# A change to a kernel

A Trainium2 kernel in raw Bass. Each change is traced through the code before it is run; then its result is given, and at the end why.

## The inputs

From the reference program:

~~~python
D_MODEL = 1024
BATCH = 1
SEQ = 1024
DEPTH = 1
DEC_BATCH = 8
DEC_SEQ = 1
PAST_LEN = 8192
PAGE_SIZE = 128
CONV_WIDTH = 3
CONV_A_WIDTH = D_MODEL // 2
SSM_WIDTH = D_MODEL // 2
SSM_GROUP = 16
SSM_GROUPS = SSM_WIDTH // SSM_GROUP
SSM_STATE = 64
D_FF = 2816
PLE_DIM = 256
NORM_EPS = 1e-6
DT_MIN = 1e-3
DT_MAX = 1e-1
IN_PROJ_WIDTH = 3 * CONV_A_WIDTH + SSM_WIDTH + 2 * D_MODEL
SPLITS = (CONV_A_WIDTH, 2 * CONV_A_WIDTH, 3 * CONV_A_WIDTH,
          3 * CONV_A_WIDTH + SSM_WIDTH, 3 * CONV_A_WIDTH + SSM_WIDTH + D_MODEL)
kernel_name = "hybrid_shortconv_s5_convffn_step"
~~~

The reference program's inputs, by name, type and shape:

~~~text
x_prompt: float32 [1, 1024, 1024]
x_sample: float32 [8, 1, 1024]
p_prompt: float32 [1, 1, 1024, 256]
p_sample: float32 [1, 8, 1, 256]
state_conv_a: float32 [1, 8, 2, 512]
state_ssm_re: float32 [1, 8, 32, 64]
state_ssm_im: float32 [1, 8, 32, 64]
state_ffn_conv: float32 [1, 8, 2, 2816]
norm_mix: float32 [1, 1024]
w_in: float32 [1, 1024, 4096]
conv_a_w: float32 [1, 3, 512]
conv_a_b: float32 [1, 512]
w_out_a: float32 [1, 512, 1024]
log_dt: float32 [1, 32]
lam_re: float32 [1, 32, 64]
lam_im: float32 [1, 32, 64]
b_re: float32 [1, 32, 64, 16]
b_im: float32 [1, 32, 64, 16]
c_re: float32 [1, 32, 16, 64]
c_im: float32 [1, 32, 16, 64]
d_skip: float32 [1, 512]
w_glu_a: float32 [1, 512, 1024]
w_glu_b: float32 [1, 512, 1024]
w_o: float32 [1, 1024, 1024]
norm_ffn: float32 [1, 1024]
w_up: float32 [1, 1024, 5632]
ffn_conv_w: float32 [1, 3, 2816]
ffn_conv_b: float32 [1, 2816]
w_down: float32 [1, 2816, 1024]
norm_ple: float32 [1, 1024]
w_ple_gate: float32 [1, 1024, 1024]
w_ple: float32 [1, 256, 1024]
norm_final: float32 [1024]
~~~

## The kernel

This version passes the check below. Parts that the changes do not touch are left out, as marked.

~~~python
import math
from contextlib import ExitStack
import concourse.bass as bass
from concourse import mybir
F32 = mybir.dt.float32
F32R = mybir.dt.float32r
I32 = mybir.dt.int32
ALU = mybir.AluOpType
ACT = mybir.ActivationFunctionType
P = 128
D = 1024
SEQ = 1024
NB = 8
T = SEQ + NB
NCH = 3
TN = T // NCH
DT = D // P
CA = D // 2
CT = CA // P
# ... lines 20 to 28 left out
NJ = G // 2
HG = 16
NS = 64
CH = 8
NC = SEQ // CH
NBLK = NC // CH
UC = NC + NB
UW = NC + 2 * NB
# ... lines 37 to 40 left out
COEF = 2 * (CH + 1)
NPOW1 = COEF + 2
# ... lines 43 to 46 left out
NPOW = A_BLOCK(3, 1) + 1
K_MIX, K_FFN, K_PLE, K_CAW, K_CAB, K_DSK, K_FW, K_FB = 0, 8, 16, 24, 36, 40, 44, 110
NK1, NK2 = 44, 88
IN_H, IN_B, IN_C, IN_U, IN_GA, IN_GS = 0, 4, 8, 12, 16, 24
N_U, N_P2, G_P2 = 0, 4, 4
N_P3, G_P3 = 16, 16
# ... lines 53 to 57 left out
N_DOWN_END = N_END + 3
N_P7, G_P7 = N_DOWN_END + DT, G_END + 3
N_PW0, N_G1 = N_P7 + 1, N_P7 + 2
# ... lines 61 to 68 stand in the diff
def M_IN(q):
    return M_G + 4 + 4 * q
def M_YO(q):
    return M_IN(CT) + 4 * q
# ... lines 73 to 84 left out
        self.eng, self.sem, self.n, self.i, self.per = eng, sem, 0, None, 0
    def link(self, ins):
        ins.then_inc(self.sem, 1)
        self.n += 1
        self.eng.wait_ge(self.sem, self.n if self.i is None else self.i * self.per + self.n)
# ... lines 90 to 95 left out
def decoder_step(nc, a, out):
    ctx = ExitStack()
    with ctx:
        def sem(name):
            return ctx.enter_context(nc.semaphore(name))
        base = (nc.sbuf_base + 31) // 32 * 32
        TB4 = 4 * T
        A0 = base
        B0 = A0 + 16 * TB4
        C0 = B0 + 8 * TB4
        D0 = C0 + 8 * TB4
        E0 = D0 + 8 * TB4
        def at(name, shape, off, dt=F32):
            return nc.alloc_sbuf_tensor_at(name, shape, dt, offset=off)
        XH = at("XH", [P, DT * T], A0, F32R)
        XL = at("XL", [P, DT * T], A0 + 8 * TB4, F32R)
# ... lines 112 to 119 left out
        XN = at("XN", [P, DT, D], B0)
        W1T = at("W1T", [P, 2, NJ, CH * HG], B0)
        MT = at("MT", [P, NJ * (CH + 1) * HG], B0 + 16384)
        BB = at("BB", [P, 2, NJ, HG], B0 + 16384 + 9216)
        MTP = at("MTP", [P, NJ // 2 * (CH + 1) * HG], B0 + 16384 + 9216 + 2048)
# ... lines 125 to 130 left out
        SST = at("SST", [NB + 1, 2 * NJ * P], B0)
        AP = at("AP", [NJ, NPOW, P], C0)
        tiny0 = C0 + NPOW * 512
        LAM = at("LAM", [NJ, 2, P], tiny0)
        LDT = at("LDT", [NJ, 2], tiny0 + 1024)
# ... lines 136 to 140 left out
        KF = at("KF", [NJ, 2, P], tiny0 + 3136)
        CS = at("CS", [NJ, 2, P], tiny0 + 4160)
        Q1 = at("Q1", [NJ, 4, P], tiny0 + 5184)
        Q2 = at("Q2", [NJ, 4, P], tiny0 + 7232)
        W1 = at("W1", [P, 2, NJ, P], C0)
# ... lines 146 to 153 left out
        PHW = at("PHW", [P, 2 * D], C0 + 24576, F32R)
        PLW = at("PLW", [P, 2 * D], C0 + 16384, F32R)
        OST = at("OST", [NB + 2, CA + FF], C0)
        XT = at("XT", [P, DT * T], D0)
# ... lines 158 to 164 stand in the diff
        YST = at("YST", [P, 2, 2, UC], D0 + 27776 + 4 * NPOW * NJ)
        YGH = at("YGH", [P, CT * T], D0, F32R)
        YGL = at("YGL", [P, CT * T], D0 + CT * TB4, F32R)
# ... lines 168 to 171 left out
        WH = at("WH", [P, 2 * D], W0 + 8192, F32R)
        WL = at("WL", [P, 2 * D], W0 + 16384, F32R)
        T0 = W0 + 24576
        TA = at("TA", [P, T], T0)
        TBf = at("TB", [P, T], T0 + TB4)
# ... lines 177 to 183 stand in the diff
        IDN = at("IDN", [P, P], k0)
        ONES = at("ONES", [P, P], k0 + 512)
        KV = at("KV", [P, NK1 + NK2], k0 + 1024)
        CB = at("CB", [P, CT + FT, 2 * NB], k0 + 1024 + 544)
# ... lines 188 to 192 left out
        SSQ = at("SSQ", [P, 2, 16], k0 + 5440 + 1024)
        EP = at("EP", [P, 1], k0 + 6464 + 128)
        TSC = at("TSC", [P, 8], T0)
        SSC = at("SSC", [P, 4], k0 + 6592 + 32)
# ... lines 197 to 200 left out
        w2scr = nc.dram_tensor("w2scr", [P, 2, NJ, P], F32, kind="Internal").ap()
        sscr = nc.dram_tensor("sscr", [CT, P, 4, 2, UC], F32, kind="Internal").ap()
        s_idn = sem("s_idn")
        s_lam = sem("s_lam")
# ... lines 205 to 207 left out
        s_cn = sem("s_cn")
        s_bn = sem("s_bn")
        s_x = [sem(f"s_x{k}") for k in range(len(XSTEPS))]
        s_md = sem("s_md")
        s_mf = sem("s_mf")
# ... lines 213 to 220 left out
        s_xe = [sem("s_xe0"), sem("s_xe1")]
        s_xh1 = sem("s_xh1")
        s_xl1 = sem("s_xl1")
# ... lines 224 to 233 left out
        s_xsp = sem("s_xsp")
        s_xr = [sem("s_xr0"), sem("s_xr1")]
        s_ang = sem("s_ang")
        s_sin = sem("s_sin")
        s_pow = sem("s_pow")
        s_w1t = sem("s_w1t")
        s_w2 = sem("s_w2")
        s_bbp = sem("s_bbp")
        s_z = sem("s_z")
        s_to = sem("s_to")
        s_us = [sem(f"s_us{q}") for q in range(CT)]
        s_ul = [sem(f"s_ul{q}") for q in range(CT)]
        s_uz = sem("s_uz")
        s_scan = sem("s_scan")
        s_w2s = sem("s_w2s")
        s_wc = sem("s_wc")
        s_sst = sem("s_sst")
        s_sc = [sem(f"s_sc{q}") for q in range(CT)]
# ... lines 252 to 267 left out
        s_fb = sem("s_fb")
        s_fc = sem("s_fc")
        s_ge = sem("s_ge")
# ... lines 271 to 276 stand in the diff
        s_p = sem("s_p")
        s_ph = sem("s_ph")
        s_sp = sem("s_sp")
# ... lines 280 to 290 left out
        def bank(k):
            return PS[:, 6 + k % 2, :]
# ... lines 293 to 299 left out
        def power_rows(eng, link, o, v, js, n, tmp, sign, between=()):
# ... lines 301 to 319 left out
        def _(sp):
# ... lines 321 to 329 left out
            def load(slot, src, tiles=DT, off=0):
                dst = WST[:, slot, off * P:(off + tiles) * P].rearrange("p (k n) -> p k n", n=P)
# ... lines 332 to 342 stand in the diff
                n = a[name].shape[1] // P
                sp.dma_start(VA1[k:k + n, :], a[name][0].rearrange(row, p=P)).then_inc(s_vec, 16)
            sp.dma_start(VA1[K_CAW:K_CAB, :], a["conv_a_w"][0].rearrange("k (t p) -> (k t) p", p=P)).then_inc(s_vec, 16)
# ... lines 346 to 351 stand in the diff
                    sp.dma_start(CN[:, c, :, twice, :],
                                 a[name][0].rearrange("(e g) h p -> (g h) e p", e=4)).then_inc(s_cn, 16)
            for c, name in enumerate(("b_re", "b_im")):
                sp.dma_start(BN[:, c, :, :], a[name][0].rearrange("(j two) p h -> (two p) j h", two=2)).then_inc(s_bn, 16)
# ... lines 356 to 363 left out
            for r in range(2):
                sp.wait_ge(s_xe[r], DT + 1)
            sp.dma_start(xscr.rearrange("m p t -> p m t"), XT[:, :].rearrange("p (m t) -> p m t", t=T)).then_inc(s_xsp, 16)
            def conv_group(g):
# ... lines 368 to 376 stand in the diff
                    sp.dma_start(U[r * HG:(r + 1) * HG, :, NB:NB + NC], src[:, :, i * NC:(i + 1) * NC]).then_inc(s_ul[q], 16)
                sp.dma_start(U[0:HG, :, 0:NB], src[:, :, SEQ:T]).then_inc(s_ul[q], 16)
                sp.dma_start(U[P - HG:P, :, NB + NC:UW], src[:, :, SEQ:T]).then_inc(s_ul[q], 16)
            def states_turn(q):
                sp.wait_ge(s_scan, q + 1)
                sp.dma_start(sscr[q], S[:, 4 * q:4 * q + 4, :, 0:UC]).then_inc(s_sst, 16)
                sp.wait_ge(s_sst, 16 * (q + 1))
                for c in range(2):
# ... lines 385 to 438 stand in the diff
                sp.wait_ge(s_yl2, i + 1)
                for g in range(8):
                    sp.dma_start(TA[g * HG:(g + 1) * HG, 0:SEQ].rearrange("h (i c) -> h i c", c=NC),
                                 yscr[i * 8 + g].rearrange("(i h) c -> h i c", h=HG)[:, :, 0:NC]).then_inc(s_yl, 16)
                    sp.dma_start(TA[g * HG:(g + 1) * HG, SEQ:T], yscr[i * 8 + g, 0:HG, NC:UC]).then_inc(s_yl, 16)
# ... lines 444 to 492 left out
            sp.wait_ge(s_mf, M_OUT + 15)
# ... lines 494 to 499 left out
            for c, part in enumerate(("re", "im")):
                half = SST[:, c * NJ * P:(c + 1) * NJ * P]
                sp.dma_start(out[f"ssm_{part}_p"][0].rearrange("b g p -> b (g p)"), half[0:1, :]).then_inc(s_so, 16)
                sp.dma_start(out[f"ssm_{part}_s"][0].rearrange("b g p -> b (g p)"), half[1:1 + NB, :]).then_inc(s_so, 16)
            sp.wait_ge(s_po, N_P8)
            sp.dma_start(GF[:, :], a["norm_final"].rearrange("(o n) -> o n", o=1).to_broadcast([P, D])).then_inc(s_gf, 16)
# ... lines 506 to 515 left out
        def _(pool):
            own = _Steps(pool, s_pl)
            nc.gpsimd.memset(IDN[:, :], 0.0).then_inc(s_idn, 1)
            nc.gpsimd.memset(ONES[:, :], 1.0).then_inc(s_idn, 1)
            nc.gpsimd.memset(EP[:, :], EPS).then_inc(s_idn, 1)
# ... lines 521 to 524 left out
            def lo(g, slot, tiles=DT):
                pool.wait_ge(s_wh, g + 1)
                w = slice(slot * D, slot * D + tiles * P)
                nc.gpsimd.tensor_tensor(WL[:, w], WST[:, slot, 0:tiles * P], WH[:, w].bitcast(F32),
                                        ALU.subtract).then_inc(s_wl, 1)
            def clear_sum():
                own.link(nc.gpsimd.memset(RS[:, :], 0.0))
            def add_squares(m, sq):
# ... lines 533 to 551 stand in the diff
                lo(m * 2 + (G_P3 + 2), 0)
            with pool.Fori(0, DT) as m:
                lo(m * 2 + (G_P4 + 1), 1)
                lo(m * 2 + (G_P4 + 2), 0)
# ... lines 556 to 587 left out
        def _(act):
            own = _Steps(act, s_ac)
            copy = lambda o, i, f=ACT.Copy, **k: nc.scalar.activation(o, i, f, **k)
            def hi(g, slot, n_first, tiles=DT, i=None, per_trip=0):
                act.wait_ge(s_stage[slot], _stage_count(g, i, per_trip))
                if n_first is not None:
                    act.wait_ge(s_po, n_first)
                copy(WH[:, slot * D:slot * D + tiles * P], WST[:, slot, 0:tiles * P]).then_inc(s_wh, 1)
            def evict_misc(k, o, i, **kw):
                act.wait_ge(s_md, k + 1)
                copy(o, i, **kw).then_inc(s_mf, 1)
            def split_hi(count, xt, m, gain, sq, sums):
                if not isinstance(sums, int):
                    act.wait_ge(s_acc, sums)
                copy(tile(XH, m), xt, scale=gain).then_inc(s_xh, 1)
                if isinstance(sums, int):
                    act.wait_ge(s_acc, sums)
                copy(sq[:, :], xt, ACT.Square).then_inc(s_sq, 1)
            def rms(count, n):
                act.wait_ge(s_nm, count)
                copy(v3(RS[:, :]), set3(n + 1), ACT.Sqrt, bias=EP[:, :], scale=1.0 / D).then_inc(s_rt, 1)
# ... lines 609 to 614 left out
            def x_evict(t):
                w = P if t < DT else NB
                act.wait_ge(s_xt, 2 * t + 1)
                copy(X3[:, 0:4, t * P:t * P + w], bank(0)[:, :].rearrange("p (m t) -> p m t", t=P)[:, :, 0:w]).then_inc(s_xe[0], 1)
            def split_x(c):
                for r in range(2):
                    act.wait_ge(s_xe[r], 3 * (c + 1))
                for m in range(DT):
                    copy(tile(XH, m)[:, UCOL[c]:UCOL[c + 1]], tile(XT, m)[:, UCOL[c]:UCOL[c + 1]],
                         scale=KV[:, K_MIX + m:K_MIX + m + 1]).then_inc(s_xh1, 1)
            def squares(c):
                for t in range(3 * c, 3 * c + 3):
                    act.wait_ge(s_xt, 2 * t + 2)
                    rows, ssq = (XN[:, t, :], SSQ[:, 0, t:t + 1]) if t < DT else (XS[:, :], SSQ[0:NB, 0, t:t + 1])
                    copy(rows, rows, ACT.Square, accum_out=ssq).then_inc(s_xq, 1)
            def roots(c):
                act.wait_ge(s_xq, 3 * c + 3)
                copy(SSQ[:, 1, 3 * c:3 * c + 3], SSQ[:, 0, 3 * c:3 * c + 3], ACT.Sqrt,
                     bias=EP[:, :], scale=1.0 / D).then_inc(s_xs, 1)
            def rs_evict(c):
                evict_misc(M_RS[c], RS[:, UCOL[c]:UCOL[c + 1]], bank(M_RS[c])[:, 0:UCOL[c + 1] - UCOL[c]])
            def store_u(q):
                act.wait_ge(s_ev, N_U + q + 1)
                ut = (TA, TBf)[q % 2][:, 0:SEQ].rearrange("p (i c) -> p i c", i=CH)
# ... lines 639 to 669 stand in the diff
                for two in range(2):
# ... lines 671 to 694 stand in the diff
                    evict_misc(k, S[:, 4 * q + j, :, NB:SW], bank(k)[:, 0:2 * UC].rearrange("p (c n) -> p c n", n=UC))
            def evict_y(q):
                for s in range(4):
# ... lines 698 to 701 left out
                    act.wait_ge(s_mf, k + 1)
                    act.dma_start(yscr[8 * q + 2 * s:8 * q + 2 * s + 2].rearrange("g p c -> p g c"),
                                  YST[:, s % 2, :, :]).then_inc(s_ys[s % 2], 16)
            def tap(q):
                act.wait_ge(s_ci, q + 1)
                copy(TA[:, :], TBf[:, :], ACT.Identity, scale=KV[:, K_CAW + 2 * CT + q:K_CAW + 2 * CT + q + 1],
                     bias=KV[:, K_CAB + q:K_CAB + q + 1]).then_inc(s_cb, 1)
# ... lines 709 to 736 stand in the diff
            conv_hi(2, 0)
            conv_hi(2, 1)
# ... lines 739 to 750 left out
            def tiles_p3(i):
                for j in range(2):
# ... lines 753 to 756 left out
                    copy(tile(TF, m), tile(TF, m), ACT.Sigmoid).then_inc(s_sa, 1)
# ... lines 758 to 763 left out
                copy(TC[:, SEQ:T], TA[:, SEQ:T], ACT.Gelu_apprx_tanh).then_inc(s_yg, 1)
                act.wait_ge(s_yg, i * 3 + 2)
                copy(tile(YGH, i), TC[:, :]).then_inc(s_yg, 1)
# ... lines 767 to 769 left out
            with act.Fori(0, 4) as i:
                for j in range(2):
# ... lines 772 to 775 left out
                    copy(TA[:, :], TA[:, :], ACT.Sigmoid).then_inc(s_sg, 1)
                    act.wait_ge(s_po, i * 6 + (n + 2))
                    act.wait_ge(s_tf, i * 2 + (j + 1))
                    copy(v3(TBf[:, :]), set3(n + 1), ACT.Sigmoid).then_inc(s_ev, 1)
                    act.wait_ge(s_tf, i * 2 + (j + 2))
                    copy(tile(TH, i * 2 + j), TA[:, :]).then_inc(s_th, 1)
# ... lines 782 to 868 left out
            for t in range(DT + 1):
# ... lines 870 to 875 left out
                copy(root, ssq, ACT.Sqrt, bias=EP[0:w, :], scale=1.0 / D).then_inc(s_ss, 1)
        @block.vector
        def _(dve):
            own = _Steps(dve, s_dv)
# ... lines 880 to 895 left out
            def x_evict(t):
                w = P if t < DT else NB
                dve.wait_ge(s_xt, 2 * t + 2)
                nc.vector.tensor_copy(X3[:, 4:8, t * P:t * P + w],
                                      bank(1)[:, :].rearrange("p (m t) -> p m t", t=P)[:, :, 0:w]).then_inc(s_xe[1], 1)
            def split_x(c):
                for r in range(2):
                    dve.wait_ge(s_xe[r], 3 * (c + 1))
                for m in range(DT):
                    u = slice(UCOL[c], UCOL[c + 1])
                    dve.wait_ge(s_xh1, DT * c + m + 1)
                    stt(tile(XL, m)[:, u], tile(XT, m)[:, u], KV[:, K_MIX + m:K_MIX + m + 1], tile(XH, m)[:, u].bitcast(F32),
                        ALU.mult, ALU.subtract).then_inc(s_xl1, 1)
            def inverse_roots(c):
# ... lines 910 to 921 stand in the diff
            for t in range(6, 9):
                x_evict(t)
            split_x(2)
            dtb = DTM[:, :].unsqueeze(2).to_broadcast([NJ, 2, NS])
            lre, lim = LAM[:, 0, :], LAM[:, 1, :]
            half = "j (two p) -> j two p"
            two = lambda v: v.rearrange(half, two=2)
# ... lines 929 to 940 left out
            ts_(KF[:, :, :], KF[:, :, :], -3.1415925, 3.1415925, ALU.max, ALU.min).then_inc(s_ang, 1)
# ... lines 942 to 946 left out
            def split_lo(count, xt, m, gain):
                dve.wait_ge(s_xh, count + 1)
                stt(tile(XL, m), xt, gain, tile(XH, m).bitcast(F32), ALU.mult, ALU.subtract).then_inc(s_xl, 1)
            def evict_u(q):
                n = N_U + q
                dve.wait_ge(s_po, n + 1)
                if q >= 2:
                    dve.wait_ge(s_us[q - 2], 32)
                if q == 0:
                    dve.wait_ge(s_mf, M_RS[2] + 1)
# ... lines 957 to 959 left out
                for c in range(NCH):
                    u0, u1 = UCOL[c], min(UCOL[c + 1], SEQ)
                    i0 = PS[:, 3 * (n % 2) + c, 0:u1 - u0].rearrange("p (b k i) -> p i k b", k=CH, i=CH)
# ... lines 963 to 968 stand in the diff
            link(nc.vector.memset(AP[:, A_POW(0, 1), :], 0.0))
            link(tt(AP[:, A_POW(1, 0):A_POW(1, 1) + 1, :], CS[:, :, :], mag, ALU.mult))
# ... lines 971 to 979 left out
            link(tt(AP[:, COEF, :], E2[:, :], E3[:, :], ALU.mult))
            link(tt(E2[:, :], E1[:, :], lim, ALU.mult))
# ... lines 982 to 989 stand in the diff
                q1, q2 = Q1[:, 0:n, :], Q2[:, 0:n, :]
                tt(q1, rows(src, 0), b[0], ALU.mult).then_inc(s_dv, 1)
                link2(tt(q2, rows(src, 1), b[1], ALU.mult))
                link(tt(rows(dst, 0), q1, q2, ALU.subtract))
                tt(q1, rows(src, 0), b[1], ALU.mult).then_inc(s_dv, 1)
# ... lines 995 to 1011 left out
            link(nc.vector.tensor_copy(AP[:, A_CHUNK(1, 0):A_CHUNK(1, 0) + 2, :], AP[:, r(8, 0):r(8, 0) + 2, :]))
            r = A_CHUNK
# ... lines 1014 to 1023 stand in the diff
            mt = MT[:, 0:NJ * HG].rearrange("p (j h) -> p j h", h=HG)
            link(tt(BB[:, 0], BN[:, 0], cf[0], ALU.mult))
            link(tt(mt, BN[:, 1], cf[1], ALU.mult))
            link(tt(BB[:, 0], BB[:, 0], mt, ALU.subtract))
# ... lines 1028 to 1042 stand in the diff
                t1, t2 = (x[:, 0:n].rearrange("p (c a b) -> p c a b", c=2, a=NJ) for x in (ST1, ST2))
                pw = [APT[:, row + c:row + c + 1, :].unsqueeze(3).to_broadcast([P, 2, NJ, w]) for c in range(2)]
                tt(t1, src, pw[0], ALU.mult)
# ... lines 1046 to 1049 left out
            def scan_steps(first, end):
                for i in range(first, end):
                    cmac2(blk[:, :, :, i, :], blk[:, :, :, i - 1, :], A_POW(CH, 0), NBLK)
            def scan_levels(first, end):
                for lv in range(first, end):
                    d = 1 << lv
                    w = NBLK - d
                    cmac2(blk[:, :, :, CH - 1, d:], blk[:, :, :, CH - 1, 0:w], A_BLOCK(lv, 0), w)
# ... lines 1058 to 1076 left out
            def scan_spread(q):
# ... lines 1078 to 1107 left out
            dve.wait_ge(s_us[2], 32)
            dve.wait_ge(s_us[3], 32)
            def conv_h(q):
                if q:
                    dve.wait_ge(s_vl, q)
                scaled(N_P2 + 3 * q, TA[:, :])
            def conv_c(q):
                n = N_P2 + 3 * q
                scaled(n + 1, TBf[:, :])
                dve.wait_ge(s_ev, n + 2)
                tt(TBf[:, :], TBf[:, :], TA[:, :], ALU.mult).then_inc(s_ci, 1)
                dve.wait_ge(s_ci, q + 1)
                nc.vector.tensor_copy(LAST[:, q, :], TBf[:, SEQ - 2:T])
            def conv_b(q):
                n = N_P2 + 3 * q
                scaled(n + 2, TC[:, :])
                dve.wait_ge(s_cb, q + 1)
                link(conv(TA, TBf, q, q, CT, K_CAW))
                dve.wait_ge(s_ev, n + 3)
                tt(TA[:, :], TA[:, :], TC[:, :], ALU.mult).then_inc(s_va, 1)
                dve.wait_ge(s_va, q + 1)
# ... lines 1129 to 1160 stand in the diff
            dve.wait_ge(s_vl, CT)
            nc.vector.tensor_copy(SSC[:, 0:1], EP[:, :]).then_inc(s_yl2, 1)
            dve.wait_ge(s_md, M_YO(CT))
# ... lines 1164 to 1176 left out
            dve.wait_ge(s_yl2, CT + 1)
            nc.vector.tensor_copy(SSC[:, 0:1], EP[:, :]).then_inc(s_tf, 1)
            nc.vector.tensor_copy(SSC[:, 1:2], EP[:, :]).then_inc(s_tl, 1)
# ... lines 1180 to 1297 left out
        def _(pe):
            mm, tr = nc.tensor.matmul, nc.tensor.transpose
            def product(n, wait_n, slot_off, ks, xh, xl, ready=None, wh=WH, wl=WL):
                if not isinstance(wait_n, int) or wait_n >= 2:
                    pe.wait_ge(s_ev, wait_n - 1)
                last = None
                for k in range(ks):
                    if ready is not None:
                        ready(k)
                    w = slice(slot_off + k * P, slot_off + (k + 1) * P)
                    for r, (ww, xx) in enumerate(((wh, xh), (wh, xl), (wl, xh))):
                        for c in range(NCH):
                            cols = slice(k * T + c * TN, k * T + (c + 1) * TN)
                            last = mm(PS[:, 3 * (n % 2) + c, 0:TN], ww[:, w], xx[:, cols],
                                      start=(k == 0 and r == 0), stop=(k == ks - 1 and r == 2))
                last.then_inc(s_po, 1)
            def group(g):
                pe.wait_ge(s_wl, g + 1)
            def misc(k):
                if k >= 2:
                    pe.wait_ge(s_mf, k - 1)
                return bank(k)
# ... lines 1320 to 1329 left out
            def x_turn(t):
                w = P if t < DT else NB
                if t in XSTEPS:
                    pe.wait_ge(s_x[XSTEPS.index(t)], 16)
# ... lines 1334 to 1340 stand in the diff
                        src = XN[:, t, f] if t < DT else XS[:, f]
                        last = tr(bank(half)[:, m * P:m * P + w], src, IDN[0:w, 0:w])
                    last.then_inc(s_xt, 1)
            def u_chunk(n, c, first):
                w = UCOL[c + 1] - UCOL[c]
                if c == 0:
                    group(n)
                for k in range(DT):
                    if first:
                        pe.wait_ge(s_xl1, DT * c + k + 1)
                    ws = slice(n * D + k * P, n * D + (k + 1) * P)
                    for r, (ww, xx) in enumerate(((WH, XH), (WH, XL), (WL, XH))):
                        last = mm(PS[:, 3 * n + c, 0:w], ww[:, ws], xx[:, k * T + UCOL[c]:k * T + UCOL[c + 1]],
                                  start=(k == 0 and r == 0), stop=(k == DT - 1 and r == 2))
                if c == NCH - 1:
                    last.then_inc(s_po, 1)
# ... lines 1357 to 1368 left out
            def rs_turn(c):
                pe.wait_ge(s_rs, c + 1)
                b = misc(M_RS[c])
                for t in range(3 * c, 3 * c + 3):
                    w = P if t < DT else NB
# ... lines 1374 to 1387 stand in the diff
            u_chunk(1, 0, False)
# ... lines 1389 to 1406 stand in the diff
            b = misc(M_CB)
            for t in range(CT + FT):
                last = tr(b[:, 16 * t:16 * (t + 1)], CBN[:, t * P:(t + 1) * P], IDN[0:16, 0:16])
            last.then_inc(s_md, 1)
# ... lines 1411 to 1416 left out
            last.then_inc(s_md, 1)
            u_product(2)
            u_product(3)
            def powers(s):
                r0, r1 = ((0, NPOW1), (NPOW1, NPOW))[s]
                pe.wait_ge(s_pow, s + 1)
                b = misc(M_AP + s)
                for r in range(r0, r1):
# ... lines 1425 to 1443 stand in the diff
                    for idx in range(4):
                        for c in range(2):
                            last = mm(b[0:2 * HG, idx * P:(idx + 1) * P], BBP[:, c, 4 * s + idx, :],
                                      W2[:, c, 4 * s + idx, 0:P], start=(c == 0), stop=(c == 1))
                    last.then_inc(s_md, 1)
            def inputs_to_states(q):
                pe.wait_ge(s_ul[q], 160)
                for j in range(4):
                    b = misc(M_IN(q) + j)
# ... lines 1453 to 1466 stand in the diff
                    for idx in range(2):
                        gl = 2 * s + idx
                        o = b[:, idx * UC:(idx + 1) * UC]
                        mm(o, WC[:, 8 * q + gl, :], SC[q][:, gl, :], start=True, stop=False)
                        last = mm(o, TO[:, 8 * q + gl, :], UU[q % 2][:, gl, NB:UW], start=False, stop=True)
                    last.then_inc(s_md, 1)
            def conv_product(q, part):
# ... lines 1474 to 1487 stand in the diff
            conv_product(3, 0)
            conv_product(3, 1)
# ... lines 1490 to 1504 left out
            def gate(n, wait_n, g):
                group(g)
                product(n, wait_n, 0, DT, XH, XL)
# ... lines 1508 to 1515 left out
            def glu(n, wait_n, g):
                group(g)
                product(n + 1, wait_n + 1, D, CT, YGH, YGL, lambda k: pe.wait_ge(s_yl2, k + 2))
                product(n + 2, wait_n + 2, D + CT * P, CT, YGH, YGL)
# ... lines 1520 to 1528 left out
            with pe.Fori(0, 4) as i:
                for j in range(2):
                    group(i * 2 + (G_P5 + j))
                    product(N_P5 + j, i * 2 + (N_P5 + j), j * D, DT, TH, TL, lambda k: pe.wait_ge(s_tl, k + 2))
# ... lines 1533 to 1640 left out
~~~

## The check

Each version is built for the chip and then run in the instruction-level simulator with its race detector on. The run must end, and the outputs must be finite and agree with the reference within bounds. A version can fail by a data race, a semaphore race, a deadlock, NaN or inf, wrong values, a read of memory that it has not written, or a refusal by the build. The simulator fills memory that was never written with NaN and refuses most reads of bytes that still belong to an earlier tile.

## Change 1, to the kernel above

~~~diff
--- before.py
+++ after.py
@@ -61,8 +61,9 @@
 N_P7L, G_P7L = N_P7 + 4, G_P7 + 2
 N_P8 = N_P7L + 12
 M_VEC = 0
-M_RS = (1, 2, 5)
-M_CT, M_CB, M_S0 = 3, 6, 7
+M_CT = 1
+M_RS = (3, 4, 5)
+M_CB, M_S0 = 6, 7
 M_AP = 8
 M_W1 = M_AP + 2
 M_G = M_W1 + 8
@@ -158,7 +159,7 @@
         W2 = at("W2", [P, 2, NJ, (CH + 1) * HG], D0)
         S = at("S", [P, NJ, 2, SW], D0)
         SC = [at(f"SC{q}", [P, CH, UC], D0 + 32 * SW * q) for q in range(CT)]
-        UU = [at(f"U{b}", [P, CH, UW], D0 + 18560 + 4 * CH * UW * b) for b in range(2)]
+        UU = [at(f"U{b}", [P, CH, UW], (D0 + 18560, C0 + 16384)[b // 2] + 4 * CH * UW * (b % 2)) for b in range(4)]
         GB = at("GB", [2 * HG, NJ, P], B0)
         BBP = at("BBP", [P, 2, NJ, 2 * HG], B0 + 8192)
         APT = at("APT", [P, NPOW, NJ], D0 + 27776)
@@ -177,7 +178,7 @@
         TC = at("TC", [P, T], T0 + 2 * TB4)
         XS = at("XS", [NB, D], T0)
         BN = at("BN", [P, 2, NJ, HG], T0 + 2 * TB4)
-        CTT = at("CTT", [P, 2, NJ, HG], T0 + 2 * TB4 + 2048)
+        CTT = at("CTT", [P, 2, NJ, HG], tiny0 + 9280)
         ST1 = at("ST1", [P, 512], T0 + 2 * TB4)
         ST2 = at("ST2", [P, 512], T0 + 2 * TB4 + 2048)
         k0 = T0 + 3 * TB4
@@ -271,6 +272,7 @@
         s_g = sem("s_g")
         s_gh = sem("s_gh")
         s_gl = sem("s_gl")
+        s_pc = sem("s_pc")
         s_dst = sem("s_dst")
         s_dh = sem("s_dh")
         s_dl = sem("s_dl")
@@ -332,11 +334,7 @@
                 sp.dma_start(dst, src).then_inc(s_stage[slot], 16)
             def tiles_of(w, col):
                 return w[:, :, bass.ts(col, P)]
-            pair = "(j two) p -> j (two p)"
             load(0, tiles_of(win, IN_U))
-            sp.dma_start(LAM[:, 0, :], a["lam_re"][0].rearrange(pair, two=2)).then_inc(s_lam, 16)
-            sp.dma_start(LAM[:, 1, :], a["lam_im"][0].rearrange(pair, two=2)).then_inc(s_lam, 16)
-            sp.dma_start(LDT[:, :], a["log_dt"][0].rearrange("(j two) -> j two", two=2)).then_inc(s_lam, 16)
             row = "(t p) -> t p"
             for k, name in ((K_MIX, "norm_mix"), (K_FFN, "norm_ffn"), (K_PLE, "norm_ple"),
                             (K_CAB, "conv_a_b"), (K_DSK, "d_skip")):
@@ -346,6 +344,10 @@
             sp.dma_start(VA2[0:3 * FT, :], a["ffn_conv_w"][0].rearrange("k (t p) -> (k t) p", p=P)).then_inc(s_vec, 16)
             sp.dma_start(VA2[3 * FT:4 * FT, :], a["ffn_conv_b"][0].rearrange(row, p=P)).then_inc(s_vec, 16)
             load(1, tiles_of(win, IN_U + 1))
+            pair = "(j two) p -> j (two p)"
+            sp.dma_start(LAM[:, 0, :], a["lam_re"][0].rearrange(pair, two=2)).then_inc(s_lam, 16)
+            sp.dma_start(LAM[:, 1, :], a["lam_im"][0].rearrange(pair, two=2)).then_inc(s_lam, 16)
+            sp.dma_start(LDT[:, :], a["log_dt"][0].rearrange("(j two) -> j two", two=2)).then_inc(s_lam, 16)
             sp.wait_ge(s_x[-2], 16)
             for c, name in enumerate(("c_re", "c_im")):
                 for twice in range(2):
@@ -368,9 +370,7 @@
                 q, part = divmod(g - G_P2, 3)
                 sp.wait_ge(s_wl, g - 1)
                 load(g % 2, tiles_of(win, (IN_H, IN_C, IN_B)[part] + q))
-            conv_group(G_P2)
-            def load_u(q):
-                U = UU[q % 2]
+            def load_u(q, U):
                 src = uscr[q * P:(q + 1) * P, :].rearrange("(g h) t -> h g t", h=HG)
                 for r in range(CH):
                     i = CH - 1 - r
@@ -385,54 +385,51 @@
                     for two in range(2):
                         rows = SC[q][c * NS:(c + 1) * NS, :, :].rearrange("n (j two) u -> n two j u", two=2)[:, two]
                         sp.dma_start(rows, sscr[q, two * NS:(two + 1) * NS, :, c, :]).then_inc(s_sc[q], 16)
+            conv_group(G_P2)
             conv_group(G_P2 + 1)
             sp.wait_ge(s_uz, 1)
-            sp.wait_ge(s_us[0], 32)
-            load_u(0)
+            for q in (0, 1):
+                sp.wait_ge(s_us[q], 32)
+                load_u(q, UU[q])
             conv_group(G_P2 + 2)
-            conv_group(G_P2 + 3)
-            sp.wait_ge(s_us[1], 32)
-            load_u(1)
-            conv_group(G_P2 + 4)
-            sp.wait_ge(s_w2, 2)
-            sp.dma_start(w2scr, W2[:, :, :, HG:HG + P]).then_inc(s_w2s, 16)
+            sp.wait_ge(s_uz, 2)
             for q in (2, 3):
                 sp.wait_ge(s_us[q], 32)
-                sp.wait_ge(s_md, M_IN(q - 2) + 4)
-                load_u(q)
+                load_u(q, UU[q])
+                conv_group(G_P2 + 1 + q)
             conv_group(G_P2 + 5)
+            sp.wait_ge(s_w2, 1)
+            sp.dma_start(w2scr, W2[:, :, :, HG:HG + P]).then_inc(s_w2s, 16)
+            conv_group(G_P2 + 6)
+            conv_group(G_P2 + 7)
+            sp.wait_ge(s_mf, M_G + 4)
             sp.wait_ge(s_z, 1)
-            sp.wait_ge(s_mf, M_G + 4)
             for r in range(CH):
                 i = CH - 1 - r
                 for two in range(2):
                     rows = TO[r * HG:(r + 1) * HG, :, :].rearrange("h (j two) n -> h two j n", two=2)[:, two]
                     sp.dma_start(rows[:, :, i * HG:P], GB[two * HG:(two + 1) * HG, :, 0:P - i * HG]).then_inc(s_to, 16)
-            conv_group(G_P2 + 6)
-            for q in (0, 1):
-                sp.wait_ge(s_md, M_IN(q + 2) + 4)
-                load_u(q)
             sp.wait_ge(s_w2s, 16)
             for c in range(2):
                 for two in range(2):
                     rows = WC[c * NS:(c + 1) * NS, :, :].rearrange("n (j two) m -> n two j m", two=2)[:, two]
                     sp.dma_start(rows, w2scr[two * NS:(two + 1) * NS, c, :, :]).then_inc(s_wc, 16)
-            for g in range(G_P2 + 7, G_P2 + 11):
+            for g in range(G_P2 + 8, G_P2 + 12):
                 conv_group(g)
             states_turn(0)
-            conv_group(G_P2 + 11)
-            states_turn(1)
             def p3_loads(i, j):
                 m = i * 2 + j
                 sp.wait_ge(s_wl, i * 4 + (G_P3 + 2 * j - 1))
                 load(0, tiles_of(win, m + IN_GA))
                 if isinstance(i, int):
-                    states_turn(2 + j)
+                    states_turn((1, 3)[j])
                 sp.wait_ge(s_wl, i * 4 + (G_P3 + 2 * j))
                 load(1, tiles_of(woa, m), CT)
                 if isinstance(i, int):
+                    if j == 0:
+                        states_turn(2)
                     sp.wait_ge(s_md, M_YO(j) + 4)
-                    load_u(2 + j)
+                    load_u(2 + j, UU[j])
             def y_loads(i):
                 for r in range(2):
                     sp.wait_ge(s_ys[r], 32 if isinstance(i, int) else 32 * CT)
@@ -533,19 +530,25 @@
                 pool.wait_ge(s_sq, m + 1)
                 pool.wait_ge(s_acc, m + 1)
                 nc.gpsimd.tensor_tensor(RS[:, :], RS[:, :], sq[:, :], ALU.add).then_inc(s_acc, 1)
+            def clear_u(pair):
+                for U in UU[2 * pair:2 * pair + 2]:
+                    nc.gpsimd.memset(U[:, :, 0:NB], 0.0)
+                    last = nc.gpsimd.memset(U[:, :, NB + NC:UW], 0.0)
+                last.then_inc(s_uz, 1)
             for g in range(4):
                 lo(g, g % 2)
-            pool.wait_ge(s_mf, M_AP + 1)
-            for U in UU:
-                nc.gpsimd.memset(U[:, :, 0:NB], 0.0)
-                last = nc.gpsimd.memset(U[:, :, NB + NC:UW], 0.0)
-            last.then_inc(s_uz, 1)
-            power_rows(nc.gpsimd, own.link, W2, CTT, range(NJ // 2), CH + 1, MTP, -1,
-                       (lambda: None, lambda: lo(4, 0))).then_inc(s_w2, 1)
-            pool.wait_ge(s_mf, M_W1)
+            pool.wait_ge(s_xl1, NCH * DT)
+            pool.wait_ge(s_xsp, 16)
+            clear_u(0)
+            lo(4, 0)
+            lo(5, 1)
+            pool.wait_ge(s_mf, M_AP + 2)
+            clear_u(1)
+            for g in range(6, 10):
+                lo(g, g % 2)
+            pool.wait_ge(s_md, M_IN(CT))
             nc.gpsimd.memset(TO[:, :, :], 0.0).then_inc(s_z, 1)
-            lo(5, 1)
-            for g in range(G_P2 + 2, G_P3 + 1):
+            for g in range(10, G_P3 + 1):
                 lo(g, g % 2)
             with pool.Fori(0, DT) as m:
                 lo(m * 2 + (G_P3 + 1), 1, CT)
@@ -639,31 +642,23 @@
                 act.dma_start(uscr[q * P:(q + 1) * P, 0:SEQ].rearrange("p (i c) -> p i c", i=CH), ut).then_inc(s_us[q], 16)
                 act.dma_start(uscr[q * P:(q + 1) * P, SEQ:T], US[:, q, :]).then_inc(s_us[q], 16)
             act.wait_ge(s_idn, 5)
+            copy(SSC[:, 2:3], EP[:, :])
             x_evict(0)
             x_evict(1)
-            evict_misc(M_VEC, KV[:, :], bank(M_VEC)[:, 0:NK1 + NK2])
             hi(0, 0, None)
             x_evict(2)
+            evict_misc(M_VEC, KV[:, :], bank(M_VEC)[:, 0:NK1 + NK2])
             act.wait_ge(s_mf, M_VEC + 1)
             split_x(0)
             hi(1, 1, None)
+            squares(0)
             for t in range(3, 6):
                 x_evict(t)
             split_x(1)
-            squares(0)
+            squares(1)
             for t in range(6, 9):
                 x_evict(t)
             split_x(2)
-            roots(0)
-            squares(1)
-            roots(1)
-            squares(2)
-            roots(2)
-            act.wait_ge(s_ang, 1)
-            copy(CS[:, :, :], KF[:, :, :], ACT.Sin).then_inc(s_sin, 1)
-            hi(2, 0, N_U + 1)
-            rs_evict(0)
-            rs_evict(1)
             for c in range(2):
                 act.wait_ge(s_md, M_CT + c + 1)
                 both = bank(M_CT + c)[:, :].rearrange("p (j two h) -> p two j h", two=2, h=HG)
@@ -671,24 +666,39 @@
                     rows = slice(two * NS, two * NS + NS)
                     last = copy(CTT[rows, c, :, :], both[rows, two], scale=(1.0, -1.0)[c])
                 last.then_inc(s_mf, 1)
-            rs_evict(2)
+            roots(0)
+            roots(1)
+            squares(2)
+            roots(2)
+            hi(2, 0, N_U + 1)
+            for c in range(3):
+                rs_evict(c)
             hi(3, 1, N_U + 2)
             evict_misc(M_CB, CB[:, :, :], bank(M_CB)[:, 0:(CT + FT) * 16].rearrange("p (t n) -> p t n", n=16))
             evict_misc(M_S0, S0[:, :, :, :], bank(M_S0)[:, 0:256].rearrange("p (c j b) -> p c j b", c=2, b=NB))
+            act.wait_ge(s_ang, 1)
+            copy(CS[:, :, :], KF[:, :, :], ACT.Sin).then_inc(s_sin, 1)
             store_u(0)
             store_u(1)
+            def powers(k):
+                r0, r1 = ((0, NPOW1), (NPOW1, NPOW))[k]
+                evict_misc(M_AP + k, APT[:, r0:r1, :], bank(M_AP + k)[:, 0:(r1 - r0) * NJ].rearrange("p (r j) -> p r j", j=NJ))
+            def conv_hi(q, part):
+                g = 3 * q + part
+                hi(G_P2 + g + 2, g % 2, N_P2 + g + 1)
             hi(4, 0, N_U + 3)
             store_u(2)
             hi(5, 1, N_P2)
             act.wait_ge(s_xl1, NCH * DT)
             act.wait_ge(s_xsp, 16)
-            for k, (r0, r1) in enumerate(((0, NPOW1), (NPOW1, NPOW))):
-                evict_misc(M_AP + k, APT[:, r0:r1, :], bank(M_AP + k)[:, 0:(r1 - r0) * NJ].rearrange("p (r j) -> p r j", j=NJ))
+            powers(0)
             store_u(3)
-            hi(G_P2 + 2, 0, N_P2 + 1)
+            conv_hi(0, 0)
+            powers(1)
+            conv_hi(0, 1)
             W1f = W1[:, :, :, :].rearrange("p c j n -> p (c j) n")
-            for s in range(8):
-                evict_misc(M_W1 + s, W1f[:, 4 * s:4 * s + 4, :], bank(M_W1 + s)[:, :].rearrange("p (j n) -> p j n", n=P))
+            for k in range(8):
+                evict_misc(M_W1 + k, W1f[:, 4 * k:4 * k + 4, :], bank(M_W1 + k)[:, :].rearrange("p (j n) -> p j n", n=P))
             def evict_states(q):
                 for j in range(4):
                     k = M_IN(q) + j
@@ -709,28 +719,21 @@
             def va_hi(q):
                 act.wait_ge(s_va, q + 1)
                 if q == 0:
-                    act.wait_ge(s_w2, 2)
                     act.wait_ge(s_bbp, 1)
                 if q == 2:
                     act.wait_ge(s_to, 32 * CH)
                 copy(tile(VA, VA_HI[q]), TA[:, :]).then_inc(s_vh, 1)
-            def conv_hi(q, part):
-                g = 3 * q + part
-                hi(G_P2 + g + 2, g % 2, N_P2 + g + 1)
-            conv_hi(0, 1)
+            conv_hi(0, 2)
             tap(0)
-            conv_hi(0, 2)
-            for s in range(4):
-                evict_misc(M_G + s, GB[:, 4 * s:4 * s + 4, :],
-                           bank(M_G + s)[0:2 * HG, :].rearrange("p (j n) -> p j n", n=P))
+            conv_hi(1, 0)
+            conv_hi(1, 1)
+            va_hi(0)
+            for k in range(4):
+                evict_misc(M_G + k, GB[:, 4 * k:4 * k + 4, :],
+                           bank(M_G + k)[0:2 * HG, :].rearrange("p (j n) -> p j n", n=P))
             act.wait_ge(s_w2s, 16)
-            evict_states(0)
-            evict_states(1)
-            va_hi(0)
-            conv_hi(1, 0)
-            evict_states(2)
-            evict_states(3)
-            conv_hi(1, 1)
+            for q in range(CT):
+                evict_states(q)
             tap(1)
             conv_hi(1, 2)
             va_hi(1)
@@ -910,12 +913,11 @@
                 dve.wait_ge(s_xs, c + 1)
                 r = SSQ[:, 1, 3 * c:3 * c + 3]
                 nc.vector.reciprocal(r, r).then_inc(s_rs, 1)
-            x_evict(0)
+            for t in range(3):
+                x_evict(t)
+            split_x(0)
             dve.wait_ge(s_lam, 48)
             exp_small(DTM[:, :], LDT[:, :], E1[:, 0:2], E2[:, 0:2], EI[:, 0:2])
-            x_evict(1)
-            x_evict(2)
-            split_x(0)
             for t in range(3, 6):
                 x_evict(t)
             split_x(1)
@@ -963,6 +965,8 @@
                     i1 = RS[:, u0:u1].rearrange("p (b k i) -> p i k b", k=CH, i=CH)
                     last = tt(o[:, :, :, u0 // 64:u1 // 64], i0, i1, ALU.mult)
                 last.then_inc(s_ev, 1)
+            evict_u(0)
+            evict_u(1)
             dve.wait_ge(s_sin, 1)
             mag = Q1[:, 0:1, :].to_broadcast([NJ, 2, P])
             link(nc.vector.memset(AP[:, A_POW(0, 0), :], 1.0))
@@ -982,8 +986,6 @@
             link(tt(Q1[:, 0, :], aim, lre, ALU.mult))
             link(tt(E2[:, :], Q1[:, 0, :], E2[:, :], ALU.subtract))
             link(tt(AP[:, COEF + 1, :], E2[:, :], E3[:, :], ALU.mult))
-            evict_u(0)
-            evict_u(1)
             def cmul(dst, src, by, n):
                 rows = lambda r, c: AP[:, r:r + 2 * n, :].rearrange("j (n c) p -> j n c p", c=2)[:, :, c, :]
                 b = [AP[:, by + c:by + c + 1, :].to_broadcast([NJ, n, P]) for c in range(2)]
@@ -1014,10 +1016,11 @@
             cmul(r(2, 0), r(1, 0), r(1, 0), 1)
             cmul(r(3, 0), r(1, 0), r(2, 0), 2)
             cmul(r(5, 0), r(1, 0), r(4, 0), 4)
+            evict_u(2)
             for k in range(3):
                 cmul(A_BLOCK(k + 1, 0), A_BLOCK(k, 0), A_BLOCK(k, 0), 1)
             nc.vector.tensor_copy(Q1[:, 0, 0:1], AP[:, NPOW - 1, 0:1]).then_inc(s_pow, 1)
-            evict_u(2)
+            evict_u(3)
             dve.wait_ge(s_mf, M_AP + 1)
             dve.wait_ge(s_bn, 32)
             cf = [APT[:, COEF + c, :].unsqueeze(2).to_broadcast([P, NJ, HG]) for c in range(2)]
@@ -1028,15 +1031,6 @@
             link(tt(BB[:, 1], BN[:, 1], cf[0], ALU.mult))
             link(tt(mt, BN[:, 0], cf[1], ALU.mult))
             link(tt(BB[:, 1], BB[:, 1], mt, ALU.add))
-            power_rows(nc.vector, link, W1T, BB, range(NJ), CH, MT, 1,
-                       (lambda: None, lambda: evict_u(3))).then_inc(s_w1t, 1)
-            power_rows(nc.vector, link, W2, CTT, range(NJ // 2, NJ), CH + 1, MT, -1).then_inc(s_w2, 1)
-            dve.wait_ge(s_md, M_G)
-            link(nc.vector.memset(BBP[:, :, :, :], 0.0))
-            for two in range(2):
-                rows = slice(two * NS, two * NS + NS)
-                last = nc.vector.tensor_copy(BBP[rows, :, :, two * HG:(two + 1) * HG], BB[rows, :, :, :])
-            last.then_inc(s_bbp, 1)
             blk = S[:, :, :, 2 * NB:SW].rearrange("p j c (i b) -> p c j i b", i=CH)
             def cmac2(dst, src, row, w):
                 n = 2 * NJ * w
@@ -1129,32 +1123,37 @@
             def va_lo(q):
                 dve.wait_ge(s_vh, q + 1)
                 tt(tile(VA, VA_HI[q] + 1), TA[:, :], tile(VA, VA_HI[q]).bitcast(F32), ALU.subtract).then_inc(s_vl, 1)
-            conv_h(0)
+            power_rows(nc.vector, link, W1T, BB, range(NJ), CH, MT, 1, (lambda: None, lambda: conv_h(0))).then_inc(s_w1t, 1)
             conv_c(0)
-            conv_b(0)
+            power_rows(nc.vector, link, W2, CTT, range(NJ), CH + 1, MT, -1, (lambda: None, lambda: conv_b(0))).then_inc(s_w2, 1)
+            dve.wait_ge(s_md, M_G)
+            link(nc.vector.memset(BBP[:, :, :, :], 0.0))
+            for two in range(2):
+                rows = slice(two * NS, two * NS + NS)
+                last = nc.vector.tensor_copy(BBP[rows, :, :, two * HG:(two + 1) * HG], BB[rows, :, :, :])
+            last.then_inc(s_bbp, 1)
             va_lo(0)
             conv_h(1)
+            conv_c(1)
             dve.wait_ge(s_mf, M_IN(CT))
             nc.vector.memset(S[:, :, :, 0:1], 0.0)
-            scan_steps(1, 3)
-            conv_c(1)
-            scan_steps(3, 5)
+            scan_steps(1, 4)
             conv_b(1)
             va_lo(1)
-            scan_steps(5, 7)
+            scan_steps(4, 6)
             conv_h(2)
-            scan_steps(7, CH)
-            scan_levels(0, 2)
+            scan_steps(6, CH)
+            scan_levels(0, 1)
             conv_c(2)
-            scan_levels(2, 4)
+            scan_levels(1, 4)
             scan_samples()
             conv_b(2)
             va_lo(2)
             scan_spread(0)
             conv_h(3)
             scan_spread(1)
+            scan_spread(2)
             conv_c(3)
-            scan_spread(2)
             scan_spread(3)
             conv_b(3)
             va_lo(3)
@@ -1334,7 +1333,7 @@
                 for half in range(2):
                     if t:
                         pe.wait_ge(s_xe[half], t)
-                    if t == 2 and half == 0:
+                    if t == 3 and half == 0:
                         pe.wait_ge(s_mf, M_VEC + 1)
                     for m in range(4):
                         f = slice((4 * half + m) * P, (4 * half + m + 1) * P)
@@ -1374,14 +1373,13 @@
                     last = tr(b[:, (t - 3 * c) * P:(t - 3 * c) * P + w], SSQ[0:w, 1, t:t + 1].to_broadcast([w, P]), IDN[0:w, 0:w])
                 last.then_inc(s_md, 1)
             pe.wait_ge(s_idn, 5)
-            x_turn(0)
-            x_turn(1)
+            for t in range(3):
+                x_turn(t)
             pe.wait_ge(s_vec, 16 * 8)
-            pe.wait_ge(s_xe[0], 2)
+            pe.wait_ge(s_xe[0], 3)
             b = misc(M_VEC)
             tr(b[:, 0:NK1], VA1[:, :], IDN[0:NK1, 0:NK1])
             tr(b[:, NK1:NK1 + NK2], VA2[:, :], IDN[0:NK2, 0:NK2]).then_inc(s_md, 1)
-            x_turn(2)
             u_chunk(0, 0, True)
             for t in range(3, 6):
                 x_turn(t)
@@ -1389,18 +1387,18 @@
             u_chunk(0, 1, True)
             for t in range(6, 9):
                 x_turn(t)
-            u_chunk(1, 1, False)
-            u_chunk(0, 2, True)
+            pe.wait_ge(s_cn, 64)
             for r in range(2):
                 pe.wait_ge(s_xe[r], DT + 1)
-            rs_turn(0)
-            rs_turn(1)
-            pe.wait_ge(s_cn, 64)
             for c in range(2):
                 b = misc(M_CT + c)
                 for e in range(4):
                     last = tr(b[:, e * P:(e + 1) * P], CN[:, c, e, :, :].rearrange("p two n -> p (two n)"), IDN[:, :])
                 last.then_inc(s_md, 1)
+            u_chunk(1, 1, False)
+            u_chunk(0, 2, True)
+            rs_turn(0)
+            rs_turn(1)
             u_chunk(1, 2, False)
             rs_turn(2)
             pe.wait_ge(s_cbn, 32)
@@ -1425,19 +1423,21 @@
                     last = tr(b[:, (r - r0) * NJ:(r - r0 + 1) * NJ], AP[:, r, :], IDN[0:NJ, 0:NJ])
                 last.then_inc(s_md, 1)
             powers(0)
+            group(G_P2)
+            product(N_P2, N_P2, 0, DT, XH, XL)
             powers(1)
-            for part in range(2):
+            for part in (1, 2):
                 group(G_P2 + part)
-                product(N_P2 + part, N_P2 + part, part * D, DT, XH, XL)
+                product(N_P2 + part, N_P2 + part, (part % 2) * D, DT, XH, XL)
             pe.wait_ge(s_w1t, 1)
-            for s in range(8):
-                b = misc(M_W1 + s)
+            for k in range(8):
+                b = misc(M_W1 + k)
                 for j in range(4):
-                    c, jj = divmod(4 * s + j, NJ)
+                    c, jj = divmod(4 * k + j, NJ)
                     last = tr(b[:, j * P:(j + 1) * P], W1T[:, c, jj, :], IDN[:, :])
                 last.then_inc(s_md, 1)
             def responses():
-                pe.wait_ge(s_w2, 2)
+                pe.wait_ge(s_w2, 1)
                 pe.wait_ge(s_bbp, 1)
                 for s in range(4):
                     b = misc(M_G + s)
@@ -1453,14 +1453,14 @@
                     for two in range(2):
                         for c in range(2):
                             last = mm(b[two * NS:(two + 1) * NS, c * UC:(c + 1) * UC],
-                                      W1[:, c, 4 * q + j, two * NS:(two + 1) * NS], UU[q % 2][:, 2 * j + two, 0:UC],
+                                      W1[:, c, 4 * q + j, two * NS:(two + 1) * NS], UU[q][:, 2 * j + two, 0:UC],
                                       start=True, stop=True)
                     last.then_inc(s_md, 1)
             def outputs(q):
                 if q == 0:
                     pe.wait_ge(s_to, 32 * CH)
                     pe.wait_ge(s_wc, 64)
-                pe.wait_ge(s_ul[q], 320)
+                pe.wait_ge(s_ul[q], 160 * (1 + q // 2))
                 pe.wait_ge(s_sc[q], 64)
                 for s in range(4):
                     b = misc(M_YO(q) + s)
@@ -1474,14 +1474,11 @@
                 g, n = G_P2 + 3 * q + part, N_P2 + 3 * q + part
                 group(g)
                 product(n, n, (g % 2) * D, DT, XH, XL)
-            conv_product(0, 2)
+            conv_product(1, 0)
+            conv_product(1, 1)
             responses()
-            inputs_to_states(0)
-            inputs_to_states(1)
-            conv_product(1, 0)
-            inputs_to_states(2)
-            inputs_to_states(3)
-            conv_product(1, 1)
+            for q in range(CT):
+                inputs_to_states(q)
             conv_product(1, 2)
             for part in range(3):
                 conv_product(2, part)
~~~

### Trace

1. Hunks in order.
 - Indices: `M_CT` 3→1, `M_RS` (1,2,5)→(3,4,5); PSUM banks 6 and 7 by parity.
 - `UU` gets four buffers, two of them at C0+16384. `CTT` moves to tiny0+9280. New semaphore `s_pc`.
 - SP: the LAM loads come later; U loads, conv groups, `w2scr`, TO, WC and `states_turn` are reordered.
 - Pool: W2 half removed, `clear_u` in two parts, TO memset now behind `s_md`.
 - ACT: squares, CTT, roots, Sin, evictions and conv copies reordered; new `SSC[:, 2:3]` copy.
 - DVE: `evict_u` earlier, W2 entirely here, conv 0 inside `power_rows`, scan order changed.
 - PE: CT before RS, products reordered, `UU[q]`, `s_w2` 1, `s_ul` 160 or 320.

2. Misc banks. PE order is VEC 0, CT 1 and 2, RS 3, 4, 5, CB 6, S0 7; ACT evicts in the same order, so the `s_mf` counts match. VEC uses bank 6 after `s_xe[0]` 3, and `x_turn(3)` waits `s_mf` 1. CT 1 (bank 7) and CT 2 (bank 6) follow `s_xe[r]` ≥ 9 for both r. RS 3 in bank 7 waits `s_mf` 2, which is CT 1 evicted. No bank is written while it is being read.

3. Does the start block? `x_turn(2)` needs two evictions on each side, and ACT and DVE give three without needing VEC. ACT's VEC eviction follows `x_evict(2)`. `squares(0)` needs `s_xt` 6, `squares(1)` 12, `squares(2)` 18, all from transposes whose own waits are met by then. In-place squares touch XN only after the transposes that read it. `s_vec` is 5+1+2 = 8 loads. LAM needs 48, and nothing before those loads on SP waits on DVE's use of them. The `SSC` copy reads EP after `s_idn` 5. Closes.

4. CTT address. `Q1` is 4·128·4 = 2048 bytes, so `Q2` ends at tiny0+9280, where CTT begins; CTT is 2·16·16·4 = 2048 and ends at tiny0+11328. NPOW: NPOW1 = 20; chunk powers 1 to 8 take 16 rows. The code never copies into `A_BLOCK(0, 0)`, yet squares it, so it is chunk 8; three more blocks add 6 rows. NPOW = 42 on that reading, tiny0 = C0+21504, and CTT spans C0+30784 to 32832. Region C is 8·4128 = 33024, so it ends 192 bytes short of D0. The addresses of CN, CBN and some others are left out.
 CTT was at TC's upper part. Now `conv_b(0)` writes TC in the middle of the W2 build, while CTT is still read, and CTT is no longer there. BN, also under TC, was consumed by BB through `link`.

5. New UU2 and UU3: 4·8·144 = 4608 each, C0+16384 to 25600. W1 is C0 to 16384, so they abut. They overlap AP rows, LAM and KF. Can the clear hit live AP? Pool waits `s_mf` M_AP+2 = 10: both transposes of AP have been evicted, and PE began the second only after `s_pow` 2, which DVE gives after its last `cmul`. ACT read KF for Sin before `powers(0)`. CTT lies above 25600. Closes.
 UU0 and UU1 lie in XT's space. `clear_u(0)` waits `s_xl1` 24 and `s_xsp` 16: DVE has finished XT, each DVE split waited on ACT's, and the store has landed.
 SP waits `s_uz` 1 before loads 0 and 1, and `s_uz` 2 before 2 and 3. Each `load_u` is 10 DMAs, 160, which is what `inputs_to_states` waits for.

6. Reuse. `TO` must overlay something in C that the old wait on M_W1 freed; its address is left out. If it covers UU2, UU3 or CTT, is it too early? Pool waits `s_md` M_IN(4) = 22+16 = 38, so all state products have read W1 and UU, and PE had waited `s_w2`, hence CTT is consumed. SP issues TO and WC after `s_z`, so W1 is also free. `outputs(2)` reads `UU[0]` after `load_u(2, UU[0])`: 160+160 = 320. That reload waits for `M_YO(0) + 4`, when q=0 outputs are done. The parts of UU0's zero edges that `load_u` does not write stay zero. `outputs(0)` and `(1)` need only 160. Closes.

7. Startup of U, cycles? DVE `evict_u(0)` waits `s_mf` 6, which ACT gives at `rs_evict(2)`, before ACT's wait on `s_ang`. DVE gave `s_ang` earlier. `evict_u(1)` needs `s_po` 2, before `rs_turn(2)` on PE. `store_u(0)` follows Sin, with `s_ev` 1 already due. `evict_u(2)` needs product 2 (`s_ev` 1) and `s_us[0]`; `evict_u(3)` needs `s_us[1]`; both are stored before `hi(4)`. No cycle.

8. Middle, with G_P2 = 4. SP loads 4 at `s_wl` 3, 5 at 4, then U0 and U1, then 6 at `s_wl` 5. Pool's `lo(4)` follows `clear_u(0)`, which waits on nothing later. SP's `s_uz` 2 needs `powers(1)` on ACT, behind `hi(6)`, whose load 6 is already issued and whose `s_po` 5 is product 4, before `powers(1)` on PE. Product 4 needs `s_ev` 3, `evict_u(2)`, ahead of `s_pow` 2. Then load 7 at `s_wl` 6 and load 8 at 7 (`lo(6)`).
 DVE waits `s_us[3]`: `store_u(3)` follows `powers(0)` on ACT, and `evict_u(3)` is earlier on DVE. `conv_h(0)` gives `s_ev` 5, freeing product 6. W1T is then complete, PE transposes and ACT evicts eight pieces, needing no SP step.
 `conv_b(0)` needs product 6 and `tap(0)`; ACT first does `hi(8)`, load 8 issued, `s_po` 7. So `s_w2` 1 comes and SP may go on from load 9 (`s_wl` 8) to `w2scr` and load 10.

9. Does ACT stall at `hi(10)` with PE stalled at responses? `hi(10)` needs `s_po` 9 (product 8, which needs `s_ev` 7, `conv_b(0)`) and load 10, which follows `s_w2` and `lo(8)`. DVE reaches `s_bbp` after `s_md` M_G = 18, PE's last W1 transpose. `va_hi(0)` then runs, then GB. DVE does `va_lo(0)`, `conv_h(1)` (`s_po` 8) and `conv_c(1)` (`s_po` 9) before `s_mf` 38, all available. State evictions 22 to 37 match PE's order with nothing between. Pool's `lo(9)` precedes its `s_md` 38 wait, and PE needs group 10 only afterwards. Closes.

10. Dropped wait `s_w2` 2 in `va_hi(0)`. It covered a Pool build that is gone. Now W2 precedes BBP on DVE, `link(memset(BBP))` lies between, and `s_bbp` stays; MT and BB have been read. `ScalarE` overwriting them is ordered by `s_bbp`. S overwrites W2 only after `s_w2s` 16 and after the M_G evictions, so PE and the store are finished. All printed `s_w2` waits are 1 and one increment exists. MT holds 16·9·16 values, enough for `range(NJ)`.

11. Last trips. Load 15 at `s_wl` 14 needs `hi(13)`, `s_po` 12. `states_turn(0)` needs `scan_spread(0)`, behind `va_lo(2)`; `va_hi(2)` needs `s_to` 256 = 16 DMAs, issued earlier. Load 16 needs `lo(14)`; turn 1 needs spread 1 after `conv_h(3)`, `s_po` 14, groups already loaded. Load 17 at `s_wl` 16 needs `hi(15)`, `s_po` 14. Turns run 0, 1, 2, 3, matching `s_sst` 16·(q+1). Turn 2 needs spread 3rd in DVE order, before `conv_c(3)`. Part of PE's and ACT's tail order is left out; the printed waits only come earlier or equal.

12. Partial-order check on staging: `conv_c(0)` writes TBf after `s_us[3]`, `conv_h(0)` TA after `s_us[2]`. The scan's ST1/ST2 share TC with `conv_b`, all on DVE, with a `link` or a wait between. The Trainium skill, on the Vector engine, warns that reading a just-written operand needs a wait; the shown dependent steps carry `link` or a wait.

13. Weighing. No printed fault remains. The riskiest new access is the use of C0+16384 for UU2 and UU3 while AP and then TO share it; `pool.wait_ge(s_mf, M_AP + 2)` and `pool.wait_ge(s_md, M_IN(CT))` close it. Residual doubt is in left-out aliases near CTT and the hidden tail order. The forecast is a pass.

Verdict before the run: it passes the check (chance of passing: 83 in 100).

### Result

The version passed the check. It also gave the right result on a Trainium2 chip.

## Why change 1 passed

A near version read memory that it had not written, or went out of bounds:

~~~text
RuntimeError: Attempt to read data for sbuf tensor CTT_123 (id: 80) accessed memory that's potentially conflicting with
  - TC_120 (line 110, 
~~~

From that version to this one:

~~~diff
--- before.py
+++ after.py
@@ -179,5 +179,5 @@
         XS = at("XS", [NB, D], T0)
         BN = at("BN", [P, 2, NJ, HG], T0 + 2 * TB4)
-        CTT = at("CTT", [P, 2, NJ, HG], T0 + 2 * TB4 + 2048)
+        CTT = at("CTT", [P, 2, NJ, HG], tiny0 + 9280)
         ST1 = at("ST1", [P, 512], T0 + 2 * TB4)
         ST2 = at("ST2", [P, 512], T0 + 2 * TB4 + 2048)
~~~

The place most easily broken is `CTT` during the new W2 build. Change 1 makes one DVE call, `power_rows(nc.vector, link, W2, CTT, range(NJ), ...)`, and passes `conv_b(0)` as work inside it. `conv_b(0)` runs `scaled(n + 2, TC[:, :])`, which fills `TC` while `CTT` is still an input.

The old address `T0 + 2 * TB4 + 2048` is bytes 2048 to 4096 of `TC`, which holds 4128. The near version differs only in keeping it, and its message names exactly this pair: a read of `CTT_123` conflicting with `TC_120`. That the reader is the W2 build after `conv_b(0)` is likely; the message as shown names no instruction for it.

`CTT = at("CTT", [P, 2, NJ, HG], tiny0 + 9280)` keeps it right. `Q2` starts at tiny0+7232 and takes 2048 bytes, so it ends where `CTT` begins.

In the first kernel the overlap was safe: DVE's W2 half preceded `conv_h(0)`, and Pool's half preceded `lo(6)`, which `group(6)`, product 6 and hence `conv_b(0)` need.

The deciding rule, from the check and the message, is that the simulator refuses most reads of bytes that another tile has taken over. The version also gave the right result on a chip; no chip run of the near one is shown.

The trace in hindsight. The forecast was right. No step that it rests on is false, but step 11's closing clause, that the printed waits only come earlier or equal, does not hold on SP: there `states_turn(0)`, `(1)` and `(2)` now stand behind loads 15, 16 and 17, which they preceded before. Step 4 decided it: it put the old `CTT` in "TC's upper part" and saw that `conv_b(0)` writes `TC` in the middle of the W2 build, which is the near version's message. Recounted and agreeing: 9280, 4608 per U buffer, `s_md` 38, `s_ul` 160 and 320, `s_to` 256.

Step 13 ranked UU2 and UU3 as riskiest; the near version shows `CTT` against `TC` was a live one. Step 4's 42 rows rest on left-out lines, as do step 6's place of `TO`, step 11's tail order and step 12's unprinted rest of `cmac2`. The pass settles those doubts for the simulator run.

To carry over. When a change slips other work into the middle of a long build, check that no buffer this work writes shares bytes with an input the build has still to read.
